# A change to a kernel

A Trainium2 kernel in Tile for eight cores. Each change is traced through the code before it is run; then its result is given, and at the end why.

## The inputs

From the reference program:

~~~python
D_MODEL = 1024
BATCH = 1
SEQ = 512
DEPTH = 2
N_MIXERS = 2
N_A_LAYERS = (DEPTH + N_MIXERS - 1) // N_MIXERS
N_B_LAYERS = DEPTH // N_MIXERS
A_HEADS = D_MODEL // 128
A_DHEAD = D_MODEL // (2 * A_HEADS)
A_VDIM = 2 * A_DHEAD
Q_BLOCK = 128
R_HEADS = max(4, D_MODEL // 256)
R_DK = D_MODEL // R_HEADS
R_DV = 2 * R_DK
CHUNK = 128
D_FF = 4 * D_MODEL
PLE_DIM = 256
EPS = 1e-6
kernel_name = "hybrid_diffattn_retnet_sqrelu_ple"
_drawn_inputs = setup_float32
def setup_float32(seed: int = 0) -> dict:
    key = jax.random.key(0)
    ks = jax.random.split(key, 24)
    f32 = jnp.float32
    def nrm(k, shape, scale):
        return jax.random.normal(k, shape, f32) * scale
    def gain(k, shape):
        return 1.0 + 0.02 * jax.random.normal(k, shape, f32)
    return {
        "x": nrm(ks[0], (BATCH, SEQ, D_MODEL), 1.0),
        "p": nrm(ks[1], (DEPTH, BATCH, SEQ, PLE_DIM), 1.0),
        "norm_mix": gain(ks[2], (DEPTH, D_MODEL)),
        "norm_mlp": gain(ks[3], (DEPTH, D_MODEL)),
        "norm_pe": gain(ks[4], (DEPTH, D_MODEL)),
        "a_w_qkv": nrm(ks[5], (N_A_LAYERS, D_MODEL, 3 * D_MODEL), D_MODEL ** -0.5),
        "a_w_o": nrm(ks[6], (N_A_LAYERS, A_HEADS * A_VDIM, D_MODEL), (A_HEADS * A_VDIM) ** -0.5),
        "a_g_q": gain(ks[7], (N_A_LAYERS, A_DHEAD)),
        "a_g_k": gain(ks[8], (N_A_LAYERS, A_DHEAD)),
        "a_lam_q1": nrm(ks[9], (N_A_LAYERS, A_DHEAD), 0.1),
        "a_lam_k1": nrm(ks[10], (N_A_LAYERS, A_DHEAD), 0.1),
        "a_lam_q2": nrm(ks[11], (N_A_LAYERS, A_DHEAD), 0.1),
        "a_lam_k2": nrm(ks[12], (N_A_LAYERS, A_DHEAD), 0.1),
        "a_g_sub": gain(ks[13], (N_A_LAYERS, A_VDIM)),
        "r_w_in": nrm(ks[14], (N_B_LAYERS, D_MODEL, 2 * R_HEADS * R_DK + 2 * R_HEADS * R_DV), D_MODEL ** -0.5),
        "r_w_out": nrm(ks[15], (N_B_LAYERS, R_HEADS * R_DV, D_MODEL), (R_HEADS * R_DV) ** -0.5),
        "r_g_gn": gain(ks[16], (N_B_LAYERS, R_DV)),
        "mlp_w1": nrm(ks[17], (DEPTH, D_MODEL, D_FF), D_MODEL ** -0.5),
        "mlp_w2": nrm(ks[18], (DEPTH, D_FF, D_MODEL), 0.5 * D_FF ** -0.5),
        "pe_w_up": nrm(ks[19], (DEPTH, PLE_DIM, D_MODEL), PLE_DIM ** -0.5),
        "pe_w_gate": nrm(ks[20], (DEPTH, D_MODEL, D_MODEL), D_MODEL ** -0.5),
    }
def setup_float32(seed=0):
    import zlib
    import numpy as np
    out = dict(_drawn_inputs(seed))
    spreads = {}
    factors = {'norm_mlp': 4.381,
     'norm_pe': 64.0,
     'a_g_q': 3.969,
     'a_g_k': 4.388,
     'a_lam_q1': 4.81,
     'a_lam_k1': 8.0,
     'a_g_sub': 3.858,
     'r_g_gn': 58.29,
     'a_lam_q2': 8.0,
     'a_lam_k2': 8.0}
    for name, (base, spread) in spreads.items():
        noise = np.random.default_rng([zlib.crc32(name.encode()), seed]).standard_normal(out[name].shape)
        drawn = base * np.exp(spread * noise) if base else spread * noise
        out[name] = __import__('jax').numpy.asarray(drawn.astype(out[name].dtype))
    for name, factor in factors.items():
        out[name] = (out[name] * factor).astype(out[name].dtype)
    return out
def setup_inputs():
    return {k: jnp.asarray(v).astype(jnp.bfloat16) for k, v in setup_float32(0).items()}
~~~

## The kernel

This version passes the check below. Parts that the changes do not touch are left out, as marked.

~~~python
import math
from contextlib import ExitStack
import concourse.bass as bass
from concourse import mybir
from concourse.masks import make_identity
AF = mybir.ActivationFunctionType
OP = mybir.AluOpType
BF = mybir.dt.bfloat16
F32 = mybir.dt.float32
F32R = mybir.dt.float32r
ALL = [list(range(8))]
EPS = 1e-6
# ... lines 13 to 18 left out
def kernel(tc, ins, outs):
# ... lines 20 to 29 left out
    ):
        def bank(dtype=F32, shape=(128, 512)):
            return pp.tile(list(shape), dtype, name="bk", tag="bk", bufs=7)
# ... lines 33 to 35 left out
        hp_ = ph.enter_context(tc.sbuf_pool(name="ph1", bufs=1))
        sp_pid = nc.sync.partition_id()
# ... lines 38 to 40 left out
        def wload(dst, src, after=None):
            d = nc.sync.dma_start(out=dst, in_=src)
            if after is not None:
                tc.add_manual_dep(d.ins, after.ins.name, SYNC, reason="weights load window")
# ... lines 45 to 48 left out
        scr = wp.tile([128, 8, 1024], BF, name="scr", tag="big", bufs=4)
        xt = [scr[:, t, :] for t in range(4)]
# ... lines 51 to 56 left out
        ident = cp.tile([128, 128], BF, name="ident")
# ... lines 58 to 78 left out
        hT = wp.tile([128, 8, 512], F32R, name="hT", tag="big", bufs=4)
        def rows(ap):
            return ap.rearrange("(k p) c -> p k c", p=128)
        def load_big(dst, src, nk, after=None):
            for k in range(0, nk, 2):
                wload(dst[:, k:k + 2, :], src[:, k:k + 2, :], after)
        def new_big(name):
            return wp.tile([128, 8, 1024], BF, name=name, tag="big", bufs=4)
        w1, w2, wg, wu = [None] * 2, [None] * 2, [None] * 2, [None] * 2
        def load_w1(i, after=None):
            w1[i] = wp.tile([128, 8, 512], BF, name=f"w1_{i}", tag="w1")
            load_big(w1[i], rows(ins["mlp_w1"][i]), 8, after)
        def load_w2(i, after=None):
            w2[i] = wp.tile([128, 4, 1024], BF, name=f"w2_{i}", tag="w2")
            load_big(w2[i], rows(ins["mlp_w2"][i]), 4, after)
        def load_wu(i, after=None):
            wu[i] = wp.tile([128, 2, 1024], BF, name=f"wu_{i}", tag="wu")
            load_big(wu[i], rows(ins["pe_w_up"][i]), 2, after)
        isrc = rows(ins["r_w_in"][0])
        osrc = rows(ins["r_w_out"][0])
        wo = new_big("wo")
        load_big(wo, rows(ins["a_w_o"][0]), 8)
        load_w1(0)
# ... lines 102 to 108 stand in the diff
        ones2 = cp.tile([128, 128], BF, name="ones2")
        nc.vector.memset(ones2[:], 0.0)
        nc.vector.memset(ones2[0:64, 0:64], 1.0)
        nc.vector.memset(ones2[64:128, 64:128], 1.0)
        zeros = cp.tile([128, 128], BF, name="zeros")
        nc.vector.memset(zeros[:], 0.0)
        onesr = cp.tile([1, 128], F32R, name="onesr")
        nc.vector.tensor_copy(onesr[:], ones[0:1, :])
        one11 = cp.tile([1, 1], F32, name="one11")
        nc.vector.memset(one11[:], 1.0)
        eps_t = cp.tile([128, 1], F32, name="eps_t")
        nc.vector.memset(eps_t[:], EPS)
        one_t = cp.tile([128, 1], F32, name="one_t")
# ... lines 122 to 142 stand in the diff
        xall = [[t[:, h] for h in range(4)] for t in xfull]
        xall.append(xall[0])
        oT = mp.tile([128, 512], BF, name="oT")
        oall = mp.tile([128, 8, 64], BF, name="oall")
        PIECES = [(0, 2), (2, 2), (4, 2), (6, 1), (7, 1)]
        part = [mp.tile([128, n, 512], BF, name=f"part{q}") for q, (_, n) in enumerate(PIECES)]
        rsb = [mp.tile([128, 8, n, 64], BF, name=f"rsb{q}") for q, (_, n) in enumerate(PIECES)]
# ... lines 150 to 156 left out
        shared = [t[:] for t in xfull] + [oall[:]] + [t[:] for t in rsb]
        shared += [rs_all[:], ssall[:], zall[0][:], zall[1][:]]
        nsem = 32
        with tc.collective(replica_groups=ALL, shared_outs=shared, sems=nsem) as cc:
# ... lines 161 to 166 left out
                s = free.pop()
                inc = cc.remote_dma_broadcast_einops(dst, src, remote_sem=s, rearrange=pat)
                cc.wait_inc(s, inc, acquire=[dst])
            def warm_pe(n):
                b = bank(F32, (128, 4, 128))
# ... lines 172 to 191 stand in the diff
            nc.vector.tensor_copy(gv0[:], gps[:])
            gmix = lambda i: gv0[:, i * 8:i * 8 + 8]
            gv = cp.tile([128, 64], F32, name="gv")
            gmlp = lambda i: gv[:, 16 + i * 8:24 + i * 8]
            gpe = lambda i: gv[:, 32 + i * 8:40 + i * 8]
            wf = [hp_.tile([128, 8, 128], F32R, name=f"wf{j}") for j in range(3)]
            def fold_qkv(j):
                nc.vector.tensor_tensor(out=wf[j][:], in0=wqkv[j],
                                        in1=gmix(0).unsqueeze(2).to_broadcast([128, 8, 128]), op=OP.mult)
            lprod = cp.tile([128, 2, 64], F32, name="lprod")
            lam4v = lam4[:].rearrange("p (a b) d -> p a b d", b=2)
            lsum = cp.tile([128, 2], F32, name="lsum")
            lexp = cp.tile([128, 2], F32, name="lexp")
            nlam = cp.tile([128, 1], F32, name="nlam")
            xln = kp.tile([128, 4], F32, name="xln")
            xrs = kp.tile([128, 4], F32, name="xrs")
            xms = kp.tile([128, 4], F32, name="xms")
            dms = hp_.tile([128, 4, 128], BF, name="dms")
            nc.scalar.activation(out=xln[:], in_=xss[:], func=AF.Ln, scale=1.0 / 1024, bias=eps_t[:, 0:1])
            nc.scalar.activation(out=xms[:], in_=xln[:], func=AF.Exp)
# ... lines 212 to 217 stand in the diff
            gsub = cp.tile([128, 1], F32, name="gsub")
            gq = cp.tile([128, 1], F32, name="gq")
            gk = gv[:, 50:51]
            def load_pT():
                pts = []
                for i in range(2):
                    pps = bank(BF, (128, 2, 64))
                    for k in range(2):
                        nc.tensor.transpose(pps[:, k, :], po[i][:, k * 128:(k + 1) * 128], ident[0:64, 0:64])
                    t = kp.tile([128, 2, 64], BF, name=f"pT{i}")
                    nc.vector.tensor_copy(t[:], pps[:])
                    pts.append(t)
                return pts
            def times_gain(res, g, name, sl=slice(0, 8)):
                t = kp.tile([128, 8, 64], F32, name=name, tag="xg", bufs=2)
                n = sl.stop - sl.start
                nc.gpsimd.tensor_tensor(out=t[:, sl, :], in0=res[:, sl, :],
                                        in1=g[:, sl].unsqueeze(2).to_broadcast([128, n, 64]), op=OP.mult)
                return t
            qps, sqs = [], []
            for j in range(2):
                ps = bank()
                for k in range(8):
                    nc.tensor.matmul(ps[:], wf[j][:, k, :], hT[:, k, :], start=k == 0, stop=k == 7)
                qps.append(ps)
                sq = sp.tile([128, 512], BF, name="sq")
                nc.scalar.activation(out=sq[:], in_=ps[:], func=AF.Square)
                sqs.append(sq)
            vps = bank(BF, (128, 64))
            nc.tensor.transpose(vps[:], vrow[:], ident[0:64, 0:64])
# ... lines 248 to 272 stand in the diff
            nc.vector.tensor_copy(lg[:], lgs[:, bass.ds(dve_pid, 1)])
            jrow = cp.tile([1, 896], F32R, name="jrow")
            for o, j in ((0, 256), (256, 384), (384, 0)):
                nc.vector.tensor_scalar(out=jrow[:, o:o + 512 - j], in0=io[:, j:512], scalar1=slope[0:1, 0:1], scalar2=None,
# ... lines 277 to 284 stand in the diff
            def v_transpose():
                vp = bank(F32, (128, 4, 128))
                for t in range(4):
                    nc.tensor.matmul(vp[:, t, :], vt[:, t * 128:(t + 1) * 128], identr[:], start=True, stop=True)
                return vp
            aT = hp_.tile([128, 4, 512], BF, name="aT")
            xres = kp.tile([128, 8, 64], F32, name="xres0", tag="xres", bufs=2)
            nc.vector.tensor_copy(xres[:], hT[:, :, bass.ds(dve_pid * 64, 64)])
            xg = times_gain(xres, gmlp(0), "xg0")
            nc.vector.scalar_tensor_tensor(out=nlam[:], in0=lexp[:, 1:2], scalar=-0.2, in1=lexp[:, 0:1],
                                           op0=OP.add, op1=OP.subtract)
            nms = hp_.tile([128, 8], F32, name="nms")
# ... lines 297 to 306 stand in the diff
                    o = 0
                    for qb in qbs:
# ... lines 309 to 314 stand in the diff
                    for c in range(2):
                        nc.tensor.matmul(pss[c][:, o:o + n], qk[0][c * 64:c * 64 + 64, qb * 128:(qb + 1) * 128],
                                         qk[1][c * 64:c * 64 + 64, 0:n], start=False, stop=True,
                                         skip_group_check=True)
                    o += n
                o = 0
                for qb in qbs:
                    n = (qb + 1) * 128
                    for c in range(2):
                        i = qb * 2 + c
                        nc.vector.reduce_max(nms[:, i:i + 1], pss[c][:, o:o + n], axis=mybir.AxisListType.X,
                                             negate=True)
                        e = hp_.tile([128, n], BF, name=f"e{i}")
                        nc.scalar.activation(out=e[:], in_=pss[c][:, o:o + n], func=AF.Exp, bias=nms[:, i:i + 1],
                                             accum_out=sums[:, i:i + 1])
                        es[i] = e
                    o += n
# ... lines 332 to 345 stand in the diff
                for kb in range(qb + 1):
# ... lines 347 to 357 stand in the diff
                                     aT[:, kb, qb * 128:(qb + 1) * 128], start=kb == 0, stop=kb == qb)
            def norm_o(po_, half):
                sq = sp.tile([128, 256], BF, name="sqh")
                nc.scalar.activation(out=sq[:], in_=po_[:], func=AF.Square)
                ss = bank(F32, (128, 256))
                nc.tensor.matmul(ss[:], ones[:], sq[:], start=True, stop=True)
                l = sp.tile([128, 256], F32, name="ol", bufs=1)
                nc.scalar.activation(out=l[:], in_=ss[:], func=AF.Ln, scale=1.0 / 128, bias=eps_t[:, 0:1])
                r = sp.tile([128, 256], F32, name="or_", bufs=1)
# ... lines 367 to 392 stand in the diff
            nc.gpsimd.affine_select(out=dtab[:], in_=dtab[:], pattern=[[1, 512]], compare_op=OP.is_ge,
                                    fill=0.0, base=0, channel_multiplier=-1)
            pT = load_pT()
            warm_pe(4)
            def project_out(nk, lhs, rhs, xres, xg, g, xb_t, ig, name, pre=None):
                banks = [bank(F32, (128, 2, 64)) for _ in range(4)]
                if pre is not None:
                    for q in range(4):
                        nc.tensor.matmul(banks[q][:].rearrange("p a b -> p (a b)"), zeros[:], ident[:],
                                         start=True, stop=False, skip_group_check=True)
                        for mm in range(2):
                            for j, k in enumerate(pre):
                                i = nc.tensor.matmul(banks[q][:, mm, :], lhs(k, q * 2 + mm), rhs(k),
                                                     start=False, stop=False, skip_group_check=True)
                nr = kp.tile([128, 8, 64], F32, name=name, tag="xres", bufs=2)
                ks = [k for k in range(nk) if pre is None or k not in pre]
                for q in range(4):
                    for mm in range(2):
                        m = q * 2 + mm
                        for j, k in enumerate(ks):
                            last = nc.tensor.matmul(banks[q][:, mm, :], lhs(k, m), rhs(k),
                                                    start=pre is None and j == 0, stop=j == len(ks) - 1,
                                                    skip_group_check=True)
                    for mm in range(2):
                        m = q * 2 + mm
                        nc.vector.scalar_tensor_tensor(out=xb_t[:, m, :], in0=banks[q][:, mm, :],
                                                       scalar=g[:, m:m + 1], in1=xg[:, m, :], op0=OP.mult, op1=OP.add)
                    gather(xall[ig][q], xb_t[:, 2 * q:2 * q + 2, :], "R p k t -> S p k R t")
                for q in range(4):
                    nc.vector.tensor_tensor(out=nr[:, 2 * q:2 * q + 2, :], in0=banks[q][:],
                                            in1=xres[:, 2 * q:2 * q + 2, :], op=OP.add)
                return nr, last
            def xk(i, k):
                return xall[i][k // 2][:, k % 2, :, :]
            def square(xr, sl, sq):
                nc.scalar.activation(out=sq[:, sl, :], in_=xr[:, sl, :], func=AF.Square)
            def own_logs(st, name):
                l = kp.tile([128, 64], F32, name=name, tag="ownl", bufs=2)
                nc.scalar.activation(out=l[:], in_=st[:], func=AF.Ln, scale=1.0 / 1024, bias=eps_t[:, 0:1])
                return l
            def stat_mm(st, sq, ks):
                for k in ks:
                    nc.tensor.matmul(st[:], ones[:], sq[:, k, :], start=k == 0, stop=k == 7)
            def up_proj(i, g):
                u = bank(F32, (128, 8, 64))
                for m in range(8):
                    for k in range(2):
# ... lines 440 to 446 stand in the diff
                nc.gpsimd.tensor_tensor(out=tg[:], in0=t[:], in1=g.unsqueeze(2).to_broadcast([128, 8, 64]), op=OP.mult)
                return t, tg
            def mlp_ple(i, ig, xres, gnext, xb_t, send, hook, warm):
                warm_pe(warm)
                sq = sp.tile([128, 8, 64], BF, name="sqo")
                square(xres, slice(0, 8), sq)
                hp = [bank() for _ in range(4)]
                for q in range(4):
                    for m in range(4):
                        for k in (2 * q, 2 * q + 1):
                            mm_ = nc.tensor.matmul(hp[m][:], w1[i][:, k, m * 128:(m + 1) * 128], xk(ig, k),
                                                   start=k == 0, stop=k == 7)
                    hook(q, mm_)
# ... lines 460 to 462 left out
                for m in range(4):
                    rl = hp_.tile([128, 512], F32 if m == 3 else BF, name=f"rl{m == 3}", bufs=1 if m == 3 else 2)
                    nc.scalar.activation(out=rl[:], in_=hp[m][:], func=AF.Relu)
                    h = hp_.tile([128, 512], BF, name=f"h{m}")
                    if m == 3:
                        nc.scalar.activation(out=h[:], in_=rl[:], func=AF.Square)
                    else:
                        nc.vector.scalar_tensor_tensor(out=h[:], in0=hp[m][:], scalar=0.0, in1=rl[:],
                                                       op0=OP.max, op1=OP.mult)
                    hh.append(h)
                l = own_logs(st, f"lm{i}")
                rs2 = kp.tile([128, 64], F32, name=f"rs2_{i}", tag="rs2")
                nc.scalar.activation(out=rs2[:], in_=l[:], func=AF.Exp, scale=-1.0)
# ... lines 476 to 481 stand in the diff
                def ffn_out(ms, fouter):
                    pss = [bank() for _ in ms]
                    for a, b in ([(f, j) for f in range(4) for j in range(len(ms))] if fouter else
                                 [(f, j) for j in range(len(ms)) for f in range(4)]):
                        nc.tensor.matmul(pss[b][:], w2[i][:, a, ms[b] * 128:(ms[b] + 1) * 128], hh[a][:],
                                         start=a == 0, stop=a == 3)
                    for j, m in enumerate(ms):
                        q = next(q for q, (m0, n) in enumerate(PIECES) if m0 <= m < m0 + n)
                        m0, n = PIECES[q]
                        if m % 2 == 0:
                            nc.scalar.copy(part[q][:, m - m0, :], pss[j][:])
                        else:
                            nc.vector.tensor_copy(part[q][:, m - m0, :], pss[j][:])
                        if m == m0 + n - 1:
                            scatter(rsb[q][:], part[q][:], "R p m (S t) -> S p R m t")
                sq2 = sp.tile([128, 8, 64], BF, name="sqo")
                state = {}
# ... lines 499 to 515 stand in the diff
                                                in1=gnext[:, sl].unsqueeze(2).to_broadcast([128, n, 64]), op=OP.mult)
                def gate_piece(q):
                    m0, n = PIECES[q]
                    if q == 0:
                        state["z"] = [bank(F32, (128, 4, 64)) for _ in range(2)]
                        state["st"] = stat_bank()
                        for h in range(2):
                            nc.tensor.matmul(state["z"][h][:].rearrange("p a b -> p (a b)"), zeros[:], hh[0][:, 0:256],
                                             start=True, stop=False, skip_group_check=True)
                    for m in range(8):
                        for k in range(m0, m0 + n):
                            nc.tensor.matmul(state["z"][m // 4][:, m % 4, :], wg[i][:, k, m * 128:(m + 1) * 128],
                                             nb[:, k, :], start=False, stop=k == 7, skip_group_check=True)
                    stat_mm(state["st"], sq2, range(m0, m0 + n))
                ffn_out([0, 1, 2], True)
                ffn_out([3], False)
                up, upg = up_proj(i, gnext)
# ... lines 533 to 551 stand in the diff
                base = nrg if gnext is not None else nr
                sgs = []
                def gate_fn(h):
                    sl = slice(2 * h, 2 * h + 2)
# ... lines 556 to 605 stand in the diff
            xres = mlp_ple(0, 0, xres, gmix(1), xb[1], send0, hook0, 3)
            warm_pe(8)
# ... lines 608 to 614 stand in the diff
                    for k in (2 * q, 2 * q + 1):
                        mm_ = nc.tensor.matmul(qps[c][:], win[:, k, c * 128:(c + 1) * 128], xk(1, k),
                                               start=k == 0, stop=k == 7)
                if q == 1:
                    st = stat_bank()
                    stat_mm(st, sq, range(8))
# ... lines 621 to 627 stand in the diff
            qkT = []
            for c in range(4):
                t = hp_.tile([128, 512], BF, name=f"rqk{c}")
                if c % 2:
                    nc.vector.tensor_copy(t[:], qps[c][:])
                else:
                    nc.scalar.copy(t[:], qps[c][:])
                qkT.append(t)
# ... lines 636 to 644 left out
            nc.vector.scalar_tensor_tensor(out=rcs[:], in0=rc0[:], scalar=1.0 / 16, in1=rc0[:], op0=OP.mult,
                                           op1=OP.mult)
            erl = hp_.tile([1, 512], F32, name="erl", tag="gc")
            nc.scalar.activation(out=erl[:], in_=rs_flat[0:1, :], func=AF.Ln)
# ... lines 649 to 651 left out
            def ret_gate(e):
# ... lines 653 to 661 left out
                sg = hp_.tile([128, 512], F32, name="gsg")
# ... lines 663 to 695 left out
            sqs = []
            for e in range(2):
# ... lines 698 to 702 left out
                nc.scalar.activation(out=sq[:], in_=ps[:], func=AF.Square)
                sqs.append(sq)
                nc.vector.scalar_tensor_tensor(out=zT[e][:], in0=ps[:], scalar=gv[:, 51 + e:52 + e], in1=g2[e][:],
                                               op0=OP.mult, op1=OP.mult)
                if e == 0:
                    scatter(zall[0][:], zT[0][:], "R p (S t) -> S p R t")
            for e in range(2):
                nc.tensor.matmul(rss[:], ones[:], sqs[e][:], start=False, stop=e == 1)
            nc.scalar.copy(ssT[:], rss[:])
            scatter(ssall[:], ssT[:], "R p (S t) -> S p R t")
            scatter(zall[1][:], zT[1][:], "R p (S t) -> S p R t")
            hs = hp_.tile([128, 4, 64], F32, name="hs")
            sv = ssall[:].rearrange("p (h b) t -> p h b t", b=2)
            nc.vector.tensor_tensor(out=hs[:], in0=sv[:, :, 0, :], in1=sv[:, :, 1, :], op=OP.add)
            hl = hp_.tile([128, 4, 64], F32, name="hl")
            nc.scalar.activation(out=hl[:], in_=hs[:], func=AF.Ln, scale=1.0 / 512)
            hf = hp_.tile([128, 4, 64], F32, name="hf")
            nc.scalar.activation(out=hf[:], in_=hl[:], func=AF.Exp, scale=-0.5)
            zn = [hp_.tile([128, 8, 64], BF, name=f"zn{e}") for e in range(2)]
            for e in range(2):
# ... lines 723 to 728 stand in the diff
            wg[1] = new_big("wg_1")
            def hook1(q, mm_):
                if q == 0:
                    load_w2(1, mm_)
                    load_wu(1, mm_)
                if q == 1:
                    load_big(wg[1], rows(ins["pe_w_gate"][1]), 8, mm_)
            yT = kp.tile([128, 8, 64], BF, name="yT")
            ydst = [xfull[1 - q // 2][0:64, (q % 2) * 2:(q % 2) * 2 + 2] for q in range(4)]
            def send1(h):
                for q in (h,):
                    yp = bank(BF, (64, 2, 128))
                    for k in range(2):
                        nc.tensor.transpose(yp[:, k, :], yT[:, q * 2 + k, :], ident[:])
                    nc.scalar.copy(yb[q], yp[:].rearrange("p a b -> p (a b)"))
# ... lines 744 to 746 left out
            mlp_ple(1, 2, xres, None, yT, send1, hook1, 3)
            ph.close()
        order.__exit__(None, None, None)
~~~

## The check

Each version is built for the chip and then run in the instruction-level simulator with its race detector on. The run must end, and the outputs must be finite and agree with the reference within bounds. A version can fail by a data race, a semaphore race, a deadlock, NaN or inf, wrong values, a read of memory that it has not written, or a refusal by the build. The simulator fills memory that was never written with NaN and refuses most reads of bytes that still belong to an earlier tile. Tile gives a tile its slot at its first write; tiles of one tag take their slots in the order in which the code first writes them, while other ready work may be reordered; a deadlock over slots is found when the kernel is built.

## Change 1, to the kernel above

~~~diff
--- before.py
+++ after.py
@@ -102,7 +102,7 @@
         load_w2(0)
         load_wu(0)
         wg[0] = new_big("wg_0")
-        load_big(wg[0], rows(ins["pe_w_gate"][0]), 4)
+        load_big(wg[0], rows(ins["pe_w_gate"][0]), 8)
         nc.scalar.preload_act_table_set("natural_log_exp_and_others")
         ones = cp.tile([128, 128], BF, name="ones")
         nc.vector.memset(ones[:], 1.0)
@@ -122,21 +122,6 @@
         nc.vector.memset(one_t[:], 1.0)
         leps = cp.tile([1, 1], F32, name="leps")
         nc.vector.memset(leps[:], math.log(256 * EPS))
-        slopes = cp.tile([128, 8], F32, name="slopes")
-        lgs = cp.tile([128, 8], F32, name="lgs")
-        for h in range(8):
-            nc.gpsimd.memset(slopes[:, h:h + 1], 2.0 ** (-(h + 1)))
-            nc.gpsimd.memset(lgs[:, h:h + 1], math.log(1.0 - 2.0 ** (-5 - h // 2)))
-        io = hp_.tile([1, 512], F32, name="io")
-        nc.gpsimd.iota(io[:], pattern=[[1, 512]], base=-511, channel_multiplier=0,
-                       allow_small_or_imprecise_dtypes=True)
-        cmask = cp.tile([128, 128], BF, name="cmask")
-        nc.gpsimd.memset(cmask[:], 0.0)
-        nc.gpsimd.affine_select(out=cmask[:], in_=cmask[:], pattern=[[-1, 128]], compare_op=OP.is_ge,
-                                fill=-1.0e30, base=0, channel_multiplier=1)
-        io2 = hp_.tile([128, 512], F32, name="io2")
-        nc.gpsimd.iota(io2[:], pattern=[[1, 512]], base=0, channel_multiplier=-1,
-                       allow_small_or_imprecise_dtypes=True)
         dtab = cp.tile([128, 512], F32, name="dtab")
         xb = [mp.tile([128, 8, 64], BF, name=f"xb{i}") for i in range(3)]
         xfull = [mp.tile([128, 4, 2, 8, 64], BF, name=f"xfull{i}") for i in range(2)]
@@ -172,20 +157,38 @@
                 for w in range(n):
                     nc.tensor.matmul(b[:], zeros[:], zeros[:].unsqueeze(1).to_broadcast([128, 4, 128]),
                                      start=w == 0, stop=w == n - 1)
-            warm_pe(6)
+            warm_pe(4)
             xss = kp.tile([128, 4], F32, name="xss")
             def square_x(t):
-                nc.scalar.activation(out=scr[:, 7, :], in_=xt[t], func=AF.Square, accum_out=xss[:, t:t + 1])
+                if t < 1:
+                    nc.vector.scalar_tensor_tensor(out=part[0][:].rearrange("p a b -> p (a b)"), in0=xt[t], scalar=1.0,
+                                                   in1=xt[t], op0=OP.mult, op1=OP.mult, accum_out=xss[:, t:t + 1])
+                else:
+                    nc.scalar.activation(out=scr[:, 7, :], in_=xt[t], func=AF.Square, accum_out=xss[:, t:t + 1])
+            slopes = cp.tile([128, 8], F32, name="slopes")
+            lgs = cp.tile([128, 8], F32, name="lgs")
+            for h in range(8):
+                nc.gpsimd.memset(slopes[:, h:h + 1], 2.0 ** (-(h + 1)))
+                nc.gpsimd.memset(lgs[:, h:h + 1], math.log(1.0 - 2.0 ** (-5 - h // 2)))
+            io = hp_.tile([1, 512], F32, name="io")
+            nc.gpsimd.iota(io[:], pattern=[[1, 512]], base=-511, channel_multiplier=0,
+                           allow_small_or_imprecise_dtypes=True)
+            cmask = cp.tile([128, 128], BF, name="cmask")
+            nc.gpsimd.memset(cmask[:], 0.0)
+            nc.gpsimd.affine_select(out=cmask[:], in_=cmask[:], pattern=[[-1, 128]], compare_op=OP.is_ge,
+                                    fill=-1.0e30, base=0, channel_multiplier=1)
+            io2 = hp_.tile([128, 512], F32, name="io2")
+            nc.gpsimd.iota(io2[:], pattern=[[1, 512]], base=0, channel_multiplier=-1,
+                           allow_small_or_imprecise_dtypes=True)
             for t in range(4):
                 tp = bank(BF, (128, 8, 128))
                 for k in range(8):
                     nc.tensor.transpose(tp[:, k, :], xt[t][:, k * 128:(k + 1) * 128], ident[:])
                 nc.vector.tensor_copy(hT[:, 0:4, t * 128:(t + 1) * 128], tp[:, 0:4, :])
                 nc.scalar.copy(hT[:, 4:8, t * 128:(t + 1) * 128], tp[:, 4:8, :])
-                if t in (1, 2):
-                    square_x(t - 1)
-            square_x(2)
-            square_x(3)
+            for t in range(4):
+                square_x(t)
+            warm_pe(5)
             gps = bank(BF, (128, 16))
             nc.tensor.transpose(gps[:], vrow0[:], ident[0:16, 0:16])
             gv0 = cp.tile([128, 16], F32, name="gv0")
@@ -212,6 +215,15 @@
             nc.scalar.activation(out=xrs[:], in_=xln[:], func=AF.Exp, scale=-0.5)
             fold_qkv(0)
             fold_qkv(1)
+            fold_qkv(2)
+            win = new_big("win")
+            def load_win(j, after=None):
+                c0 = ((sp_pid >> 1) * 256, (sp_pid >> 1) * 256 + 1024, sp_pid * 256 + 4096, sp_pid * 256 + 2048)[j]
+                o = (0, 256, 768, 512)[j]
+                for k in (0, 4):
+                    wload(win[:, k:k + 4, o:o + 256], isrc[:, k:k + 4, bass.ds(c0, 256)], after)
+            load_win(0)
+            load_win(1)
             for t in range(4):
                 nc.vector.tensor_scalar(out=dms[:, t, :], in0=ident[:], scalar1=xms[:, t:t + 1], scalar2=64 * EPS,
                                         op0=OP.mult, op1=OP.mult)
@@ -248,25 +260,6 @@
             nc.vector.tensor_copy(gv[:], vps[:])
             nc.vector.tensor_scalar(out=gsub[:], in0=gv[:, 48:49], scalar1=0.8, scalar2=None, op0=OP.mult)
             nc.vector.tensor_scalar(out=gq[:], in0=gv[:, 49:50], scalar1=0.125, scalar2=None, op0=OP.mult)
-            fold_qkv(2)
-            vtp = bank()
-            qk = []
-            def vT_proj(ks):
-                for k in ks:
-                    nc.tensor.matmul(vtp[:], wf[2][:, k, :], hT[:, k, :], start=k == 0, stop=k == 7)
-            for j in range(2):
-                ss = bank()
-                nc.tensor.matmul(ss[:], ones[:], dms[:].rearrange("p a b -> p (a b)"), start=True, stop=False)
-                nc.tensor.matmul(ss[:], ones2[:], sqs[j][:], start=False, stop=True)
-                l = hp_.tile([128, 512], F32, name=f"qkl{j}", tag="qkl")
-                nc.scalar.activation(out=l[:], in_=ss[:], func=AF.Ln, scale=1.0 / 64)
-                r = hp_.tile([128, 512], F32, name=f"qkr{j}", tag="qkr")
-                nc.scalar.activation(out=r[:], in_=l[:], func=AF.Exp, scale=-0.5)
-                t = hp_.tile([128, 512], F32R, name=f"qk{j}")
-                nc.vector.scalar_tensor_tensor(out=t[:], in0=qps[j][:], scalar=gq[:, 0:1] if j == 0 else gk,
-                                               in1=r[:], op0=OP.mult, op1=OP.mult)
-                qk.append(t)
-            vT_proj(range(8))
             slope = cp.tile([128, 1], F32, name="slope")
             nc.vector.tensor_copy(slope[:], slopes[:, bass.ds(dve_pid, 1)])
             lg = cp.tile([128, 1], F32, name="lg")
@@ -277,8 +270,27 @@
                                         op0=OP.mult)
             nc.gpsimd.tensor_tensor(out=lprod[:], in0=lam4v[:, :, 0, :], in1=lam4v[:, :, 1, :], op=OP.mult)
             nc.vector.reduce_sum(lsum[:], lprod[:], axis=mybir.AxisListType.X)
+            vtp = bank()
+            qk = []
+            def vT_proj(ks):
+                for k in ks:
+                    nc.tensor.matmul(vtp[:], wf[2][:, k, :], hT[:, k, :], start=k == 0, stop=k == 7)
+            for j in range(2):
+                ss = bank()
+                nc.tensor.matmul(ss[:], ones[:], dms[:].rearrange("p a b -> p (a b)"), start=True, stop=False)
+                nc.tensor.matmul(ss[:], ones2[:], sqs[j][:], start=False, stop=True)
+                vT_proj(range(4 * j, 4 * j + 4))
+                l = hp_.tile([128, 512], F32, name=f"qkl{j}", tag="qkl")
+                nc.scalar.activation(out=l[:], in_=ss[:], func=AF.Ln, scale=1.0 / 64)
+                r = hp_.tile([128, 512], F32, name=f"qkr{j}", tag="qkr")
+                nc.scalar.activation(out=r[:], in_=l[:], func=AF.Exp, scale=-0.5)
+                t = hp_.tile([128, 512], F32R, name=f"qk{j}")
+                nc.vector.scalar_tensor_tensor(out=t[:], in0=qps[j][:], scalar=gq[:, 0:1] if j == 0 else gk,
+                                               in1=r[:], op0=OP.mult, op1=OP.mult)
+                qk.append(t)
             nc.scalar.activation(out=lexp[:], in_=lsum[:], func=AF.Exp)
             vt = hp_.tile([128, 512], F32R, name="vt")
+            nc.scalar.copy(vt[:], vtp[:])
             identr = hp_.tile([128, 128], F32R, name="identr")
             nc.gpsimd.tensor_copy(identr[:], ident[:])
             v = hp_.tile([128, 4, 128], BF, name="v")
@@ -297,10 +309,11 @@
             sums = hp_.tile([128, 8], F32, name="sums")
             rc = hp_.tile([128, 8], F32, name="rc")
             es, dg = {}, {}
-            def scores(qbs):
+            pre = {}
+            def score_bias(qbs):
                 w = sum((qb + 1) * 128 for qb in qbs)
                 o0 = 0 if len(qbs) == 2 else 384 + 512 - w
-                pss = [bank() for _ in range(2)]
+                pss = pre[qbs[0]] = [bank() for _ in range(2)]
                 for c in range(2):
                     nc.tensor.matmul(pss[c][:, 0:w], onesr[:], jrow[:, o0:o0 + w], start=True, stop=False,
                                      skip_group_check=True)
@@ -309,6 +322,8 @@
                         o += (qb + 1) * 128
                         nc.tensor.matmul(pss[c][:, o - 128:o], ident[:], cmask[:], start=False, stop=False,
                                          skip_group_check=True)
+            def scores(qbs):
+                pss = pre[qbs[0]]
                 o = 0
                 for qb in qbs:
                     n = (qb + 1) * 128
@@ -332,14 +347,15 @@
             def diags(qb, n):
                 i = qb * 2
                 nc.vector.reciprocal(out=rc[:, i:i + n], in_=sums[:, i:i + n])
+                nc.vector.tensor_scalar(out=rc[:, i + 1:i + n:2], in0=rc[:, i + 1:i + n:2], scalar1=nlam[:, 0:1],
+                                        scalar2=None, op0=OP.mult)
                 for c in range(n):
                     d = hp_.tile([128, 128], BF, name=f"dg{i + c}", tag="dg", bufs=8)
-                    if c % 2 == 0:
+                    if n == 4:
+                        nc.scalar.activation(out=d[:], in_=ident[:], func=AF.Copy, scale=rc[:, i + c:i + c + 1])
+                    else:
                         nc.vector.tensor_scalar(out=d[:], in0=ident[:], scalar1=rc[:, i + c:i + c + 1], scalar2=None,
                                                 op0=OP.mult)
-                    else:
-                        nc.vector.tensor_scalar(out=d[:], in0=ident[:], scalar1=rc[:, i + c:i + c + 1],
-                                                scalar2=nlam[:, 0:1], op0=OP.mult, op1=OP.mult)
                     dg[i + c] = d
             def combine(qb):
                 tp = bank(F32, (128, 4, 128))
@@ -347,11 +363,8 @@
                     for c in range(2):
                         nc.tensor.matmul(tp[:, kb, :], es[qb * 2 + c][:, kb * 128:(kb + 1) * 128], dg[qb * 2 + c][:],
                                          start=c == 0, stop=c == 1)
-                h = (qb + 2) // 2
-                qs = slice(qb * 128, (qb + 1) * 128)
-                nc.vector.tensor_copy(aT[:, 0:h, qs], tp[:, 0:h, :])
-                if qb >= 1:
-                    nc.scalar.copy(aT[:, h:qb + 1, qs], tp[:, h:qb + 1, :])
+                cp_ = nc.vector.tensor_copy if qb >= 2 else nc.scalar.copy
+                cp_(aT[:, 0:qb + 1, qb * 128:(qb + 1) * 128], tp[:, 0:qb + 1, :])
             def weighted(qb, po_):
                 for kb in range(qb + 1):
                     nc.tensor.matmul(po_[:, (qb % 2) * 128:(qb % 2) * 128 + 128], v[:, kb, :],
@@ -367,26 +380,29 @@
                 nc.scalar.activation(out=r[:], in_=l[:], func=AF.Exp, scale=-0.5)
                 nc.vector.scalar_tensor_tensor(out=oT[:, half * 256:(half + 1) * 256], in0=po_[:], scalar=gsub[:, 0:1],
                                                in1=r[:], op0=OP.mult, op1=OP.mult)
+            score_bias([3])
+            score_bias([2])
             scores([3])
             scores([2])
-            nc.vector.tensor_copy(vt[:], vtp[:])
+            score_bias([1, 0])
             diags(3, 2)
             scores([1, 0])
+            vp = v_transpose()
             diags(2, 2)
-            vp = v_transpose()
             combine(3)
+            combine(2)
             diags(0, 4)
             nc.vector.tensor_tensor(out=v[:], in0=vp[:], in1=xrs[:].unsqueeze(2).to_broadcast([128, 4, 128]),
                                     op=OP.mult)
-            combine(2)
             poh = [bank(F32, (128, 256)) for _ in range(2)]
             combine(1)
             combine(0)
             weighted(3, poh[1])
             weighted(2, poh[1])
-            norm_o(poh[1], 1)
             weighted(1, poh[0])
             weighted(0, poh[0])
+            norm_o(poh[1], 1)
+            warm_pe(1)
             norm_o(poh[0], 0)
             scatter(oall[:], oT[:], "R p (S t) -> S p R t")
             nc.scalar.activation(out=dtab[:], in_=io2[:], func=AF.Exp, scale=lg[:, 0:1])
@@ -440,7 +456,7 @@
                         nc.tensor.matmul(u[:, m, :], wu[i][:, k, m * 128:(m + 1) * 128], pT[i][:, k, :],
                                          start=k == 0, stop=k == 1)
                 t = kp.tile([128, 8, 64], F32, name=f"up{i}", tag="up", bufs=2)
-                nc.scalar.copy(t[:], u[:])
+                nc.scalar.activation(out=t[:], in_=u[:], func=AF.Copy, scale=0.5)
                 if g is None:
                     return t, t
                 tg = kp.tile([128, 8, 64], F32, name=f"upg{i}", tag="up", bufs=2)
@@ -476,6 +492,7 @@
                 nr = kp.tile([128, 8, 64], F32, name=f"xmlp{i}", tag="xres", bufs=2)
                 nb = kp.tile([128, 8, 64], BF, name=f"xmlpb{i}", tag="xmlpb")
                 gp = gpe(i)
+                xpg = times_gain(xres, gp, f"xpg{i}", slice(6, 8))
                 nrg = None
                 if gnext is not None:
                     nrg = kp.tile([128, 8, 64], F32, name=f"xmlpg{i}", tag="xg", bufs=2)
@@ -499,17 +516,19 @@
                 def reduce_piece(q):
                     m0, n = PIECES[q]
                     sl = slice(m0, m0 + n)
-                    if q == 0:
-                        state["sps"] = bank(F32, (128, 8, 64))
-                    sps = state["sps"]
+                    sps = bank(F32, (128, n, 64))
                     for r in range(8):
-                        nc.tensor.matmul(sps[:, sl, :], ident[:], rsb[q][:, r, :, :], start=r == 0, stop=r == 7)
+                        nc.tensor.matmul(sps[:], ident[:], rsb[q][:, r, :, :], start=r == 0, stop=r == 7)
                     tmp = hp_.tile([128, 2, 64], F32, name="mtmp", bufs=2)
                     rb = rs2[:].unsqueeze(1).to_broadcast([128, n, 64])
-                    nc.vector.tensor_tensor(out=tmp[:, 0:n, :], in0=sps[:, sl, :], in1=rb, op=OP.mult)
+                    nc.vector.tensor_tensor(out=tmp[:, 0:n, :], in0=sps[:], in1=rb, op=OP.mult)
+                    if n == 1:
+                        nc.vector.scalar_tensor_tensor(out=nb[:, m0, :], in0=tmp[:, 0, :], scalar=gp[:, m0:m0 + 1],
+                                                       in1=xpg[:, m0, :], op0=OP.mult, op1=OP.add)
                     nc.vector.tensor_tensor(out=nr[:, sl, :], in0=tmp[:, 0:n, :], in1=xres[:, sl, :], op=OP.add)
-                    nc.vector.tensor_tensor(out=nb[:, sl, :], in0=nr[:, sl, :],
-                                            in1=gp[:, sl].unsqueeze(2).to_broadcast([128, n, 64]), op=OP.mult)
+                    if n > 1:
+                        nc.vector.tensor_tensor(out=nb[:, sl, :], in0=nr[:, sl, :],
+                                                in1=gp[:, sl].unsqueeze(2).to_broadcast([128, n, 64]), op=OP.mult)
                     square(nr, sl, sq2)
                     if gnext is not None:
                         nc.gpsimd.tensor_tensor(out=nrg[:, sl, :], in0=nr[:, sl, :],
@@ -533,19 +552,20 @@
                 ffn_out([4, 5], False)
                 reduce_piece(0)
                 ffn_out([6], False)
+                gate_piece(0)
                 reduce_piece(1)
-                gate_piece(0)
                 ffn_out([7], False)
                 gate_piece(1)
                 reduce_piece(2)
                 reduce_piece(3)
                 gate_piece(2)
+                gate_piece(3)
                 reduce_piece(4)
-                gate_piece(3)
                 gate_piece(4)
                 l = own_logs(state["st"], f"lp{i}")
                 r = kp.tile([128, 64], F32, name=f"rp{i}", tag="rp")
                 nc.scalar.activation(out=r[:], in_=l[:], func=AF.Exp, scale=-0.5)
+                nc.scalar.preload_act_table_set("exp_and_others")
                 nr2 = None
                 if gnext is not None:
                     nr2 = kp.tile([128, 8, 64], F32, name=f"xple{i}", tag="xres", bufs=2)
@@ -556,50 +576,39 @@
                     zt = hp_.tile([128, 2, 64], F32, name=f"zt{h}")
                     nc.vector.tensor_tensor(out=zt[:], in0=state["z"][h // 2][:, (h % 2) * 2:(h % 2) * 2 + 2, :],
                                             in1=r[:].unsqueeze(1).to_broadcast([128, 2, 64]), op=OP.mult)
-                    nc.vector.tensor_scalar(out=zt[:], in0=zt[:], scalar1=-44.0, scalar2=None, op0=OP.max)
-                    nc.scalar.activation(out=zt[:], in_=zt[:], func=AF.Exp, scale=-1.0)
-                    nc.scalar.activation(out=zt[:], in_=zt[:], func=AF.Ln, bias=one_t[:, 0:1])
                     sg = hp_.tile([128, 2, 64], F32, name=f"sg{h}")
-                    nc.scalar.activation(out=sg[:], in_=zt[:], func=AF.Exp, scale=-1.0)
+                    nc.scalar.activation(out=sg[:], in_=zt[:], func=AF.Tanh, scale=0.5)
                     sgs.append(sg)
                 def apply_fn(h):
                     sl = slice(2 * h, 2 * h + 2)
                     gu = hp_.tile([128, 2, 64], F32, name=f"gu{h}")
-                    nc.vector.tensor_tensor(out=gu[:], in0=sgs[h][:], in1=upg[:, sl, :], op=OP.mult)
+                    nc.vector.scalar_tensor_tensor(out=gu[:], in0=sgs[h][:], scalar=1.0, in1=upg[:, sl, :], op0=OP.add,
+                                                   op1=OP.mult)
                     nc.vector.tensor_tensor(out=xb_t[:, sl, :], in0=gu[:], in1=base[:, sl, :], op=OP.add)
                     send(h)
-                gate_fn(0)
-                gate_fn(1)
-                gate_fn(2)
-                apply_fn(0)
-                gate_fn(3)
-                apply_fn(1)
-                apply_fn(2)
-                apply_fn(3)
+                for h in range(4):
+                    gate_fn(h)
+                for h in range(4):
+                    apply_fn(h)
                 if gnext is not None:
+                    nc.scalar.preload_act_table_set("natural_log_exp_and_others")
                     for h in range(4):
                         sl = slice(2 * h, 2 * h + 2)
-                        nc.vector.tensor_tensor(out=nr2[:, sl, :], in0=sgs[h][:], in1=up[:, sl, :], op=OP.mult)
+                        nc.vector.scalar_tensor_tensor(out=nr2[:, sl, :], in0=sgs[h][:], scalar=1.0, in1=up[:, sl, :],
+                                                       op0=OP.add, op1=OP.mult)
                         nc.vector.tensor_tensor(out=nr2[:, sl, :], in0=nr2[:, sl, :], in1=nr[:, sl, :], op=OP.add)
                 return nr2
             xres, mark = project_out(8, lambda k, m: wo[:, k, m * 128:(m + 1) * 128], lambda k: oall[:, k, :],
                                      xres, xg, gmlp(0), xb[0], 0, "xres1")
             ph.close()
             hp_ = ph.enter_context(tc.sbuf_pool(name="ph2", bufs=1, reuse_waits="tile"))
-            win = new_big("win")
+            wout = [new_big("wout0"), None]
             def hook0(q, mm_):
                 if q == 0:
-                    for k in (4, 6):
-                        wload(wg[0][:, k:k + 2, :], rows(ins["pe_w_gate"][0])[:, k:k + 2, :], mm_)
+                    load_win(2, mm_)
+                    load_win(3, mm_)
                 if q == 1:
-                    c0 = (sp_pid >> 1) * 256
-                    for k in (0, 4):
-                        wload(win[:, k:k + 4, 0:256], isrc[:, k:k + 4, bass.ds(c0, 256)], mm_)
-                        wload(win[:, k:k + 4, 256:512], isrc[:, k:k + 4, bass.ds(c0 + 1024, 256)], mm_)
-                if q == 2:
-                    for k in (0, 4):
-                        wload(win[:, k:k + 4, 768:1024], isrc[:, k:k + 4, bass.ds(sp_pid * 256 + 4096, 256)], mm_)
-                        wload(win[:, k:k + 4, 512:768], isrc[:, k:k + 4, bass.ds(sp_pid * 256 + 2048, 256)], mm_)
+                    load_big(wout[0], osrc[:, 0:8, :], 8, mm_)
             def send0(h):
                 for q in (h,):
                     gather(xall[1][q], xb[1][:, 2 * q:2 * q + 2, :], "R p k t -> S p k R t")
@@ -608,7 +617,6 @@
             sq = sp.tile([128, 8, 64], BF, name="sqo")
             square(xres, slice(0, 8), sq)
             xg = times_gain(xres, gmlp(1), "xg1")
-            wout = [new_big("wout0"), None]
             qps = [bank() for _ in range(4)]
             for q in range(4):
                 for c in range(4):
@@ -621,7 +629,6 @@
                     l1 = own_logs(st, "l1")
                     nc.scalar.activation(out=rs_own[:], in_=l1[:], func=AF.Exp, scale=-0.5)
                     gather(rs_all[:], rs_own[:], "R p t -> S p R t")
-            load_big(wout[0], osrc[:, 0:8, :], 8, mm_)
             wout[1] = new_big("wout1")
             load_big(wout[1], osrc[:, 8:16, :], 8, mm_)
             load_w1(1, mm_)
@@ -723,6 +730,7 @@
                 nc.vector.tensor_tensor(out=zn[e][:].rearrange("p (h b) t -> p h b t", b=2),
                                         in0=zall[e][:].rearrange("p (h b) t -> p h b t", b=2),
                                         in1=hf[:].unsqueeze(2).to_broadcast([128, 4, 2, 64]), op=OP.mult)
+            warm_pe(9)
             xres, mark = project_out(16, lambda k, m: wout[k // 8][:, k % 8, m * 128:(m + 1) * 128],
                                      lambda k: zn[k % 2][:, k // 2, :], xres, xg, gmlp(1), xb[2], 2, "xres4",
                                      pre=range(0, 16, 2))
~~~

### Trace

1. The hunks in order:
 - `wg[0]` loads 8 row blocks instead of 4 (tag `big`).
 - `slopes`, `lgs`, `io`, `cmask`, `io2` move into the collective block.
 - `warm_pe` counts change. `square_x(0)` runs on VectorE with junk output in `part[0]`.
 - `fold_qkv(2)` moves up. `win` is created early with `load_win(0)`, `load_win(1)`.
 - `vT_proj` is split between the two `ss` groups. `vt` is copied earlier, by ScalarE.
 - `scores` splits into `score_bias` and `scores`. `diags`, `combine` and the `norm_o` order change.
 - `up_proj` scales by 0.5. `xpg` is new (tag `xg`). `reduce_piece` takes its own bank.
 - Gate pieces are reordered and the gate uses Tanh with table preloads.
 - `hook0` and `wout0` are rearranged, and `warm_pe(9)` is added.

2. Tag `big` has 4 slots of 16 KiB. First writes in printed code order: `scr`, `wo`, `wg_0`, then `hT` at its first `tensor_copy`. `win` is the fifth, written by `load_win(0)`. Can it get a slot? `xt` is `scr[:, t, :]`; its readers are the transposes and the four `square_x`, all earlier in code, as is the ScalarE junk write to `scr[:, 7, :]`. The lines that define `wqkv` are left out; if it lies in `scr`, its last reader `fold_qkv(2)` now stands before `new_big("win")`. No printed reader of `scr` follows, so the slot comes free.

3. Later `big` tiles: `wout0`, first written in `hook0` at q == 1, finds `hT` released (last readers `vT_proj` and the `xres` copy). `wout1` follows the first `project_out`, which frees `wo`. `wg_1` finds `wg_0` free after layer 0's gate. Only `hT`, `wo` and `wg_0` must be given back, and none of their readers waits for a later tile. No slot cycle forms.

4. Does `win` hold the right columns before use? `load_win` gives (pid>>1)*256 to 0, that plus 1024 to 256, pid*256+4096 to 768, pid*256+2048 to 512, each for k 0..3 and 4..7. The removed lines gave the same pairs. `qps` reads 0..511, from loads 0 and 1. The upper half comes in `hook0` q == 0. `wg[0]` is complete: k = 0, 2, 4, 6 in steps of two, replacing the removed second half.

5. `square_x(0)`: output `part[0]`, [128, 2, 512] bf16 seen as [128, 1024], matches `xt[0]`. `accum_out` goes to `xss[:, 0:1]`, F32. Both inputs are the same SBUF tile, so their quadrants match. Does the junk collide with a scatter? `part[0]` is absent from `shared`, and its first scatter comes after `ffn_out` overwrites it locally, a tracked write after write. The accumulator must sum; the Trainium skill only says an accumulator output exists, and nothing printed contradicts a sum. This leaves some doubt, not a fault.

6. Moved constants: `slopes` and `lgs` are written in all 8 columns before the dynamic slice reads them; `io` precedes `jrow`; `cmask` precedes `score_bias`; `io2` precedes the `dtab` activation. `zeros` for `warm_pe(4)` is set earlier. All have writers.

7. `vT_proj(range(0, 4))` then `(4, 8)`: `start` at k = 0 and `stop` at k = 7 on `vtp`, with `ss` in another bank between. `first_mm` clears only its own bank, so `vtp` survives. `wf[2]` was folded earlier.

8. Bank count, tag `bk`, 7 slots. `qps`, `vtp` and `ss` are released once `qk` and `vt` are made. `score_bias([3])` takes 2, `([2])` 2, `([1, 0])` 2, and `vp` makes 7. `combine(3)` needs an eighth: the [3] pair is released by its maxima and exps, already issued. `combine(2)` takes another of that pair. `combine(1)` and `combine(0)` use the [2] pair or later frees, and `poh` is first written in `weighted`. `vp` goes after `v`. Every wait is on work earlier in code, so it terminates.

9. Score sums: for [3], w = 512, `o0` = 384, `jrow[384:896]`; [2]: w = 384, `o0` = 512; [1, 0]: w = 384, `o0` = 0. Each bank gets one `start=True` over its whole used width; mask and product then accumulate. `scores([2])` fetches `pre[2]`, and `[1, 0]` fetches `pre[1]`. The keys match.

10. `diags(3, 2)`: i = 6, `rc[:, 7:8:2]` is one column, multiplied by `nlam`. `diags(0, 4)`: i = 0, columns 1 and 3. The odd diagonals carry `nlam` once, as the old two-op form did. The ScalarE form applies a [128, 1] scale, a form the Trainium skill describes. `combine` copies 0..qb whole. In `poh[1]`, `weighted(3)` finishes its columns before `weighted(2)` clears the bits, and cleared bits leave data alone.

11. Tag `xg`, 2 slots: `xg0`, `xpg0`, `xmlpg0`, `xg1`, `xpg1`. `xmlpg0` takes `xg0`'s slot, released by `project_out`; `xg1` takes `xpg0`'s after `reduce_piece(4)`; `xpg1` takes `xmlpg0`'s. `xpg` is written at 6..7 and read only where n == 1, at m0 = 6 and 7. The value tmp*g + xres*g equals the old product.

12. Pieces: `gate_piece(0)` follows `reduce_piece(0)`, which wrote `nb[0:2]` and `sq2[0:2]`. Gates 2 and 3 follow reductions 2 and 3, and gate 4 follows reduction 4. Do banks run out? `z` holds 2; each `sps` and `ffn_out` bank is transient, and the long-held `sps` is gone, so pressure falls. `sps` starts at r = 0 in its own bank.

13. Gate: sigmoid(z) = 0.5*(1 + tanh(z/2)). `up` carries 0.5 and `(sg + 1) * up` completes it, in both `gu` and `nr2`; `upg` derives from the scaled `t`. Table sets: the Trainium skill on ScalarE puts tanh in `exp_and_others`. The preload follows the Ln and Exp of `r`; `send1` uses only a copy; layer 0 then reloads the Ln/Exp set. Whether `order` pins these is in left-out lines, but the same page says a load is placed before each activation needing one.

14. Collectives: the number of gathers and scatters per layer is unchanged, with no new remote destination. `rsb` reads for layer 0 still precede the `xb` gathers that lead to layer 1. `warm_pe(9)` uses one bank before `project_out` takes four. Nothing is left open there.

15. Weighing: no certain fault appears. The riskiest new access is `win`'s early load over the slot of `scr`, closed by `fold_qkv(2)` and all `square_x` calls standing before `load_win(0)`. Residual doubt lies in `accum_out` on `scalar_tensor_tensor` and in the table preloads. A pass is the forecast.

Verdict before the run: it passes the check (chance of passing: 82 in 100).

### Result

The version passed the check.

## Why change 1 passed

A near version read memory that it had not written, or went out of bounds:

~~~text
concourse.bass_interp.WorkerFailure: Worker process crashed during simulation: 1 (exit code 1), 2 (exit code 1), 3 (exit code 1), 4 (exit code 1), 5 (exit code 1), 6 (exit code 1), 7 (exit code 1), 8 (exit code 1)
Worker 1 raised RuntimeError: Attempt to read data for sbuf tensor xss_232 (id: 53) accessed memory that's partially uninitialized
(The other workers' errors are in this exception's `raised`, and on stderr.)
~~~

From that version to this one:

~~~diff
--- before.py
+++ after.py
@@ -161,5 +161,5 @@
             xss = kp.tile([128, 4], F32, name="xss")
             def square_x(t):
-                if t < 2:
+                if t < 1:
                     nc.vector.scalar_tensor_tensor(out=part[0][:].rearrange("p a b -> p (a b)"), in0=xt[t], scalar=1.0,
                                                    in1=xt[t], op0=OP.mult, op1=OP.mult, accum_out=xss[:, t:t + 1])
@@ -187,6 +187,6 @@
                 nc.vector.tensor_copy(hT[:, 0:4, t * 128:(t + 1) * 128], tp[:, 0:4, :])
                 nc.scalar.copy(hT[:, 4:8, t * 128:(t + 1) * 128], tp[:, 4:8, :])
-            square_x(2)
-            square_x(3)
+            for t in range(4):
+                square_x(t)
             warm_pe(5)
             gps = bank(BF, (128, 16))
@@ -225,6 +225,4 @@
             load_win(0)
             load_win(1)
-            square_x(0)
-            square_x(1)
             for t in range(4):
                 nc.vector.tensor_scalar(out=dms[:, t, :], in0=ident[:], scalar1=xms[:, t:t + 1], scalar2=64 * EPS,
~~~

The place most easily broken is `xss`. `square_x(t)` fills one column of the four, `xss[:, t:t + 1]`, and `nc.scalar.activation(out=xln[:], in_=xss[:], func=AF.Ln` reads all four. `xln` then feeds `xms` and `xrs`.

In the passing version `for t in range(4): square_x(t)` stands between the transposes and that read, so columns 0 to 3 each have a writer earlier in the code. The column written by VectorE through `accum_out` is a tracked write like the others.

The near version kept only `square_x(2)` and `square_x(3)` there. It issued `square_x(0)` and `square_x(1)` after `load_win(1)`, later in the code than the Ln. The read therefore met two written columns of four, which is the message's "sbuf tensor xss_232" and "partially uninitialized". The reading instruction is not named; the Ln is likely the one.

The rule comes from the code and the message: a dependency runs from a read to writers traced before it, and a later write cannot supply it. The change from `t < 2` to `t < 1` only picks the engine.

The same placement also keeps every read of `xt` before `load_win(0)`, the first write of `win`, which needs the slot of `scr`. A fault from that order alone was not run.

On a chip. No chip run of this version is shown, and a pass in the simulator leaves that open.

The trace in hindsight. The forecast was right. Step 2 came closest: it places the four `square_x` calls before `new_big("win")`, which closes the reuse of the `scr` slot. No step sets those calls against the Ln that reads `xss`. Step 5 gives the shape and quadrants of the VectorE write but never says that all four columns precede that read, so the nearest risk closed only by accident. The pass settles, for the simulator only, the doubts of steps 5 and 15 on the `accum_out` sum. Step 2 rested on the left-out lines that define `wqkv`, and step 13 on those that define `order`.

To carry over. When per-column writers of a small statistic are moved or split between engines, list each column's writer and check that all of them stand in the code before the first instruction that reads the whole tile.
